# A change to a kernel

A Trainium2 kernel in raw Bass. Each change is traced through the code before it is run; then its result is given, and at the end why.

## The inputs

From the reference program:

~~~python
D_MODEL = 1024
BATCH = 1
SEQ = 256
DEPTH = 1
MIX_WIDTH = D_MODEL
ATT_HEADS = 8
ATT_HEAD_DIM = 64
ATT_W = ATT_HEADS * ATT_HEAD_DIM
ROPE_DIM = ATT_HEAD_DIM // 4
ROPE_THETA = 500000.0
MOBA_BLOCK = 256
MOBA_TOPK = 3
Q_BLOCK = 64
MLSTM_HEADS = 4
MLSTM_QK_DIM = 64
MLSTM_V_DIM = 128
ML_QK_W = MLSTM_HEADS * MLSTM_QK_DIM
ML_V_W = MLSTM_HEADS * MLSTM_V_DIM
MLSTM_CHUNK = 64
D_FF = 4 * D_MODEL
EPS = 1e-6
IN_SPLITS = (ATT_W, ATT_W, ATT_W, ML_QK_W, ML_QK_W, ML_V_W, ML_V_W, MLSTM_HEADS, MLSTM_HEADS)
IN_WIDTH = 3 * ATT_W + 2 * ML_QK_W + 2 * ML_V_W + 2 * MLSTM_HEADS
DEPTH_2 = 2
ATTN_HEADS = 4
HEAD_DIM = 64
ATTN_W = ATTN_HEADS * 2 * HEAD_DIM
ROT_DIM = HEAD_DIM // 4
Q_BLOCK_2 = 128
CONV_W = 512
CONV_K = 31
D_FF_2 = ((int(math.ceil(8 * D_MODEL / 3)) + 255) // 256) * 256
N_BRANCH = 2
Q_OFF = 0
K_OFF = Q_OFF + ATTN_W
V_OFF = K_OFF + ATTN_W
C_OFF = V_OFF + ATTN_W
G_OFF = C_OFF + 2 * CONV_W
N_IN = G_OFF + N_BRANCH * D_MODEL
N_MOD = 6
def setup_inputs(seed=0):
    out = dict(first_inputs(seed))
    for name, value in second_inputs(seed + 1).items():
        if name != "x":
            out[name + "_2"] = value
    return out
def setup_inputs(seed=0):
    import zlib
    import numpy as np
    out = dict(_drawn_inputs(seed))
    spreads = {}
    factors = {'b_igate': 28.357,
     'g_mlstm_out': 3.505,
     'g_mix_post': 3.405,
     'g_mlp_pre': 4.018,
     'g_mlp_post': 4.231,
     'ada_b_2': 3.423,
     'norm1_g_2': 8.0,
     'lambda_q1_2': 6.925,
     'lambda_k1_2': 5.012,
     'subln_g_2': 38.71,
     'dw_conv_b_2': 25.402,
     'conv_ln_g_2': 45.947,
     'conv_ln_b_2': 43.769,
     'norm2_g_2': 8.0,
     'final_g_2': 32.152,
     'lambda_q2_2': 2.698}
    for name, (base, spread) in spreads.items():
        noise = np.random.default_rng([zlib.crc32(name.encode()), seed]).standard_normal(out[name].shape)
        drawn = base * np.exp(spread * noise) if base else spread * noise
        out[name] = __import__('jax').numpy.asarray(drawn.astype(out[name].dtype))
    for name, factor in factors.items():
        out[name] = (out[name] * factor).astype(out[name].dtype)
    return out
~~~

## The kernel

This version passes the check below. Parts that the changes do not touch are left out, as marked.

~~~python
from contextlib import ExitStack
import numpy as np
import concourse.bass as bass
from concourse import mybir
F32 = mybir.dt.float32
F32R = mybir.dt.float32r
I32 = mybir.dt.int32
ALU = mybir.AluOpType
ACT = mybir.ActivationFunctionType
AX = mybir.AxisListType
P = 128
S = 256
# ... lines 13 to 15 left out
GF = 512
GT = GF // P
CK = 4
RING = 3
LEAD = 2
# ... lines 21 to 34 left out
LAYERS = 2
# ... lines 36 to 42 left out
LAMBDA_INIT = [0.8 - 0.6 * float(np.exp(-0.3 * l)) for l in range(LAYERS)]
MAGIC = 1.5 * 2.0 ** 23
TWO_PI = (6.28125, 0.0019350051879882812, 3.0199157663446332e-07)
PI = float(np.float32(np.pi))
# ... lines 47 to 50 left out
def constants():
    c = np.zeros((P, C_ALL), np.float32)
    i = np.arange(P)
    c[:, C_ID:C_ID + P] = np.eye(P)
    half = QK // 8
    freq = 500000.0 ** (-np.arange(0, 2 * half, 2, dtype=np.float32) / np.float32(2 * half))
# ... lines 57 to 61 left out
    tri = np.where(i[None, :] <= i[:, None], 0.0, -1e30)
    c[:, C_ADD:C_ADD + P] = tri
    c[:, C_ADD + 2 * P:C_ADD + 3 * P] = tri
    up = np.where(i[:, None] <= i[None, :], 0.0, -1e30)
# ... lines 66 to 76 left out
class Own:
    def __init__(self, eng, sem, steps):
        self.eng, self.sem, self.steps, self.n, self.last = eng, sem, steps, Tally(), None
# ... lines 80 to 84 left out
    def settle(self):
        self.eng.wait_ge(self.sem(self.last[0]), self.last[1])
def plan(t):
    chunks, groups = [], {}
    def group(name, w, cols, tiles, start=0):
        _, ids = groups.setdefault(name, (len(groups), []))
        for k in range(start, tiles, CK):
            nk = min(CK, tiles - k)
            rows = w[k * P:(k + nk) * P, :]
            parts, at = [], 0
            for lo, n in cols:
                parts.append((at, n, rows[:, lo:lo + n].rearrange("(k p) f -> p k f", p=P)))
                at += n
            ids.append(len(chunks))
            chunks.append((nk, parts))
# ... lines 100 to 108 left out
        group(("down", n), t["w_down"][0], [(n * GF, GF)], 32)
    for l in range(LAYERS):
        w = t["w_in_2"][l]
        for n in (3, 4, 0, 1, 2, 5, 6, 7, 8):
            group((l, "in", n), w, [((n + 3) * 256, 256), ((n + 5) * 256, 256)] if n in (3, 4) else [(n * GF, GF)], KD)
        for branch, w_o in (("attn", t["w_attn_o_2"][l]), ("conv", t["w_conv_o_2"][l])):
            for n in range(2):
                group((l, branch, n), w_o, [(n * GF, GF)], GT)
        for start in (0, CK):
            for n in range(2):
                group((l, "out", n), t["w_out_2"][l], [(n * GF, GF)], start + CK, start)
        for n in range(11):
            group((l, "ffn", n), t["w_ffn_in_2"][l], [(n * 256, 256), (2816 + n * 256, 256)], KD)
        for n in range(2):
            group((l, "down", n), t["w_ffn_out_2"][l], [(n * GF, GF)], 22)
    return chunks, groups
def two_blocks(nc, t, consts, out):
    chunks, groups = plan(t)
    NCH = len(chunks)
    first = {name: ids[0] for name, (_, ids) in groups.items()}
    pieces = LAYERS * ADA_GROUPS * ADA_P
    stages = [(range(first[("in", 2)] + 1, first[("out", 1)] + 1), 1, lambda c: 1.0),
              (range(groups[("out", 0)][1][1], first[(0, "in", 3)]), 5, lambda c: 0.85 if c < first[("down", 0)] else 1.3),
              (range(first[(0, "ffn", 0)], first[(1, "in", 3)]), 6, lambda c: 1.0 if c < first[(0, "down", 0)] else 0.9)]
    ada_between = {first[("up", 0)]: (0, 0, 1), first[(0, "in", 3)]: (0, 4, 1), first[(0, "ffn", 0)]: (0, 5, 1),
                   first[(1, "in", 3)]: (1, 4, 1), first[(1, "ffn", 0)]: (1, 5, 1)}
    later = {(l, q + i) for l, q, count in ada_between.values() for i in range(count)}
    ada_pos, ada_at = [], {}
    for window, count, share in stages:
        until = np.cumsum([share(c) for c in window[:-2]])
        for j in range(count * ADA_P):
            ada_pos.append(window[int(np.searchsorted(until, (j + 0.5) / (count * ADA_P) * until[-1]))])
            l, q = divmod(len(ada_pos) // ADA_P - 1, ADA_GROUPS)
            if j % ADA_P == ADA_P - 1 and (l, q) not in later:
                ada_at[ada_pos[-1] + 1] = l, q, 1
    pack, srcs = {}, [
        ("g_mix_pre", t["g_mix_pre"][0], KD), ("g_mlstm", t["g_mlstm_out"][0], MH), ("g_mix_post", t["g_mix_post"][0], KD),
        ("g_mlp_pre", t["g_mlp_pre"][0], KD), ("g_mlp_post", t["g_mlp_post"][0], KD), ("c", t["c_2"][0], KD),
        ("final", t["final_g_2"], KD)]
    for l in range(LAYERS):
        srcs += [(("norm1", l), t["norm1_g_2"][l], KD), (("norm2", l), t["norm2_g_2"][l], KD), (("subln", l), t["subln_g_2"][l], 1),
                 (("convb", l), t["dw_conv_b_2"][l], GT), (("lng", l), t["conv_ln_g_2"][l], GT), (("lnb", l), t["conv_ln_b_2"][l], GT)]
    NROW = 0
    for name, ap, tiles in srcs:
        pack[name] = (NROW, ap, tiles)
        NROW += tiles
    NMOD = LAYERS * MODS
    landed, count = [], [0] * RING
    for c, (nk, parts) in enumerate(chunks):
        count[c % RING] += 16 * len(parts)
        landed.append(count[c % RING])
    whole = [False] * NCH
    for name, (_, ids) in groups.items():
        for c in ids:
            whole[c] = len(name) == 3 and name[1] in ("attn", "conv")
    splits = list(np.cumsum([not w for w in whole]))
    with ExitStack() as ctx:
        def sb(name, shape, dt=F32, on=ctx):
            return on.enter_context(nc.sbuf_tensor(name, shape, dt))
        def ps(name, shape):
            return ctx.enter_context(nc.psum_tensor(name, shape, F32))
        sems = {}
        def sem(name):
            if name not in sems:
                sems[name] = nc.alloc_semaphore(name)
            return sems[name]
        gate_rows_dram = nc.dram_tensor("gate_rows_dram", [MH, 2 * S], F32).ap()
        mm = ps("mm", [P, 4, GF])
        pa = ps("pa", [P, GF])
        pv = [ps(f"pv{i}", [P, GF]) for i in range(3)]
        raw = sb("raw", [P, RING, CK, GF])
        hi = sb("hi", [P, RING, CK, GF], F32R)
        lo = sb("lo", [P, RING, CK, GF], F32R)
        ada_raw = sb("ada_raw", [P, ADA_RING, ADA_W])
        ada_acc = sb("ada_acc", [P, ADA_ACCS, ADA_W])
        cst = sb("cst", [P, C_ALL])
        x = sb("x", [P, KD, S])
        act_hi = sb("act_hi", [P, KD, S], F32R)
        act_lo = sb("act_lo", [P, KD, S], F32R)
        hf = sb("hf", [P, 4, S])
        sq = sb("sq", [P, KD, S])
        rstd = sb("rstd", [P, 2, S])
        tabs = sb("tabs", [P, 2, 2 * S])
        parT = sb("parT", [P, NROW])
        adabT = sb("adabT", [P, NMOD])
        modT = sb("modT", [P, NMOD])
        convw = sb("convw", [P, LAYERS * GT, TAPS])
        ca = sb("ca", [P, 2, KD])
        cols = sb("cols", [P, 40])
        small = sb("small", [P, 24])
        nlam = sb("nlam", [P, LAYERS])
        mixA = ExitStack()
        qk1 = sb("qk1", [P, KD, S], on=mixA)
        v1 = sb("v1", [P, TT, GF], on=mixA)
        early = ExitStack()
        xin = sb("xin", [P, TT, D], on=early)
        early.close()
        swapped = ExitStack()
        swap1 = sb("swap1", [P, KD, S], on=swapped)
        swapped.close()
        mqk = sb("mqk", [P, 4, S], on=mixA)
        mv = sb("mv", [P, TT, GF], on=mixA)
        mo = sb("mo", [P, 4, S], on=mixA)
        wg = sb("wg", [P, KD, F0 + MH], on=mixA)
        att = ExitStack()
        att_hi = sb("att_hi", [P, 4, S], F32R, on=att)
        att_lo = sb("att_lo", [P, 4, S], F32R, on=att)
        att.close()
        hng = sb("hng", [P, KD, S], on=mixA)
        gbias = sb("gbias", [F0 + MH, 1], on=mixA)
        gate = sb("gate", [4, 8, S], on=mixA)
        acol = sb("acol", [P, TT, 4], on=mixA)
        start = ExitStack()
        rows = sb("rows", [P, P], on=start)
        adab = sb("adab", [P, P], on=start)
        cwr = sb("cwr", [P, LAYERS, GF], on=start)
        posi = sb("posi", [1, 2 * S], I32, on=start)
        posf = sb("posf", [1, 2 * S], on=start)
        lamr = sb("lamr", [1, LAYERS * 2, 2, QK], on=start)
        lamp = sb("lamp", [1, LAYERS * 2, QK], on=start)
        start.close()
        sA = sb("sA", [P, 2, 3 * P], on=mixA)
        pA = sb("pA", [P, 2, 3 * P], on=mixA)
        ptA = sb("ptA", [P, 2, 3 * P], on=mixA)
        bcA = sb("bcA", [P, MH, 2 * S], on=mixA)
        sM = sb("sM", [P, 2, 3 * P], on=mixA)
        pM = sb("pM", [P, 2, 3 * P], on=mixA)
        emA = sb("emA", [P, 2, S], on=mixA)
        lams = sb("lams", [1, 16], on=mixA)
        hmA = qk1[:, 0:2, :]
        mixA.close()
        mixB = ExitStack()
        qk2 = sb("qk2", [P, KD, S], on=mixB)
        v2 = sb("v2", [P, TT, GF], on=mixB)
        gates = sb("gates", [P, 16, S], on=mixB)
        cu = sb("cu", [P, GT, S + TAPS - 1], on=mixB)
        cacc = sb("cacc", [P, GT, S], on=mixB)
        csq = sb("csq", [P, GT, S], on=mixB)
        on = sb("on", [P, GT, S], on=mixB)
        sB = sb("sB", [P, 2, 3 * P], on=mixB)
        pB = sb("pB", [P, 2, 3 * P], on=mixB)
        ptB = sb("ptB", [P, 3 * P], on=mixB)
        hs = sb("hs", [P, ATTN_HEADS, S], on=mixB)
        swap2 = sb("swap2", [P, KD, S], on=mixB)
        mixB.close()
        last = ExitStack()
        outt = sb("outt", [P, TT, D], on=last)
        last.close()
        u_hi = sb("u_hi", [P, 32, S], F32R)
        u_lo = sb("u_lo", [P, 32, S], F32R)
        outf = ada_raw[:, 0:2].rearrange("p a (t s) -> p (a t) s", s=S)
        ident = cst[:, C_ID:C_ID + P]
        ones = cst[:, C_ONE:C_ONE + P]
        def pcols(name):
            at, _, tiles = pack[name]
            return parT[:, at:at + tiles]
        def banks(name):
            g = groups[name][0]
            return mm[:, 2 * (g % 2):2 * (g % 2) + 2, :]
        def tile_of(src, f):
            return src[:, f // 2, (f % 2) * S:(f % 2) * S + S]
        def freed(name):
            g = groups[name][0]
            return f"group_free{g % 2}", g // 2 + 1
        ahead_of_norm = [("out", 1), ("down", 1)] + [(l, stage, 1) for l in range(LAYERS) for stage in ("out", "down")]
        todoA = [(("in", 2), 1)] + [(("in", g), j) for g in (3, 4, 5) for j in range(2)]
        def todoB(l):
            return [((l, "in", g), j) for g in (5, 6, 7, 8) for j in range(2)]
        def out_chunks(l):
            return sorted(groups[(l, "out", 0)][1] + groups[(l, "out", 1)][1])
        filled, heads_at, sums_at, squares_at = Tally(), [], [], []
        last_product = (LAYERS - 1, "down", 1)
        block = ctx.enter_context(nc.Block())
        @block.sync
        def _(sp):
            sp.dma_start(cst[:, 0:C_ADD], consts[:, 0:C_ADD]).then_inc(sem("squares_loaded"), 16)
            for half in range(2):
                f = slice(half * D // 2, (half + 1) * D // 2)
                for tt in range(TT):
                    sp.dma_start(xin[:, tt, f], t["x"][0, tt * P:tt * P + P, f]).then_inc(sem(f"x_loaded{half}"), 16)
            sp.dma_start(posi[0:1, 0:S], t["positions"]).then_inc(sem("pos_loaded"), 16)
            sp.dma_start(posi[0:1, S:2 * S], t["positions_2"]).then_inc(sem("pos_loaded"), 16)
            j = 0
            for c, (nk, parts) in enumerate(chunks):
                while j < pieces and ada_pos[j] + 3 == c:
                    i, k = j // ADA_P, j % ADA_P
                    if j >= ADA_RING:
                        sp.wait_ge(sem("ada_used"), j - ADA_RING + 1)
                    src = t["ada_w_2"][i // ADA_GROUPS, k * P:(k + 1) * P, i % ADA_GROUPS * ADA_W:(i % ADA_GROUPS + 1) * ADA_W]
                    sp.dma_start(ada_raw[:, j % ADA_RING, :], src).then_inc(sem(f"ada_loaded{j % ADA_RING}"), 16)
                    j += 1
                if c >= RING:
                    if whole[c - RING]:
                        sp.wait_ge(sem("mm_done"), c - RING + 1)
                    else:
                        sp.wait_ge(sem("lo_done"), int(splits[c - RING]))
                if c == 2:
                    sp.dma_start(cst[:, C_ADD:], consts[:, C_ADD:]).then_inc(sem("const_loaded"), 16)
                for at, w, src in parts:
                    sp.dma_start(raw[:, c % RING, 0:nk, at:at + w], src).then_inc(sem(f"raw_loaded{c % RING}"), 16)
            for i in range(4):
                kh, tt = i // TT, i % TT
                sp.wait_ge(sem(f"out_ready{kh}"), tt + 1)
                f = slice(kh * GF, kh * GF + GF)
                sp.dma_start(out[0, tt * P:tt * P + P, f], outt[:, tt, f]).then_inc(sem("stored"), 16)
            sp.wait_ge(sem("stored"), 64)
        @block.tensor
        def _(pe):
            n = Tally()
            def bank(i):
                used = n.seen(f"bank{i}")
                n(f"bank{i}")
                if used:
                    pe.wait_ge(sem(f"bank{i}_free"), used)
                return pa if i == "a" else pv[i]
            def full(ins, i):
                ins.then_inc(sem(f"bank{i}_full"), 1)
                filled(i)
            def wait(name, by=1):
                pe.wait_ge(sem(name), n(name, by))
            def products(slot, acts):
                if len(acts) == 1:
                    return ((raw[:, slot], acts[0]),)
                a_hi, a_lo = acts
                return (hi[:, slot], a_hi), (lo[:, slot], a_hi), (hi[:, slot], a_lo)
            def tile_products(b0, slot, kk, k, tiles, acts, ends, which=range(3)):
                pairs = products(slot, acts)
                for f in tiles:
                    o = mm[:, b0 + f // 2, (f % 2) * S:(f % 2) * S + S]
                    fs = slice(f * P, f * P + P)
                    for i, (w, a) in enumerate(pairs):
                        if i in which:
                            ins = pe.matmul(o, w[:, kk, fs], a[:, k, :], start=(k == 0 and i == 0 and f % 2 == 0),
                                            stop=(ends and i == len(pairs) - 1), skip_group_check=True)
                return ins
            def begin(name, j):
                g, ids = groups[name]
                c = ids[j]
                if j == 0 and g >= 2:
                    pe.wait_ge(sem(f"group_free{g % 2}"), g // 2)
                if whole[c]:
                    pe.wait_ge(sem(f"raw_loaded{c % RING}"), landed[c])
                else:
                    pe.wait_ge(sem("lo_done"), int(splits[c]))
            def chunk(name, j, *acts, token_major=False, ready=None, per=1):
                g, ids = groups[name]
                c = ids[j]
                nk = chunks[c][0]
                begin(name, j)
                b0 = 2 * (g % 2)
                for kk in range(nk):
                    k = CK * j + kk
                    if ready == "norm_ready":
                        wait("norm_hi_ready")
                        tile_products(b0, c % RING, kk, k, range(GT), acts, False, (0, 1))
                        wait("norm_ready")
                        ins = tile_products(b0, c % RING, kk, k, range(GT), acts, j == len(ids) - 1 and kk == nk - 1, (2,))
                        continue
                    if ready and k % per == 0:
                        wait(ready)
                    ends = j == len(ids) - 1 and kk == nk - 1
                    if token_major:
                        for tt in range(TT):
                            tok = slice(tt * P, tt * P + P)
                            for i, (w, a) in enumerate(products(c % RING, acts)):
                                ins = pe.matmul(mm[:, b0 + tt, :], a[:, k, tok], w[:, kk, :], start=(k == 0 and i == 0),
                                                stop=(ends and i == 2), skip_group_check=True)
                    elif not (name in ahead_of_norm and j == len(ids) - 1):
                        ins = tile_products(b0, c % RING, kk, k, range(GT), acts, ends)
                if name in ahead_of_norm and j == len(ids) - 1:
                    for tiles, done in (((0, 1), "half_done"), ((2, 3), None)):
                        for kk in range(nk):
                            if kk == nk - 1 and done is None:
                                if name == last_product:
                                    wait("sq_added")
                                    n("sq_ready", 2)
                                    token_sums((0,))
                                else:
                                    sums_of_added()
                            ins = tile_products(b0, c % RING, kk, CK * j + kk, tiles, acts, kk == nk - 1)
                        if done:
                            ins.then_inc(sem(done), 1)
                ins.then_inc(sem("mm_done"), 1)
                if c in ada_at:
                    ada_sums(c, ada_at)
            def ada_sums(c, where, part=None):
                l, q, count = where[c]
                for a in range(count) if part is None else (part,):
                    i = l * ADA_GROUPS + q + a
                    pe.wait_ge(sem("ada_used"), (i + 1) * ADA_P)
                    b = bank(2) if a == 0 else pv[2]
                    for f in range(ADA_T):
                        to = a * ADA_T + f
                        ins = pe.matmul(b[:, to:to + 1], ada_acc[:, i % ADA_ACCS, f * P:(f + 1) * P], ones[:, 0:1], start=(to == 0), stop=True,
                                        skip_group_check=True)
                    if a == count - 1:
                        full(ins, 2)
            def product(name, *acts, **kw):
                for j in range(len(groups[name][1])):
                    chunk(name, j, *acts, **kw)
            def sum_squares():
                bank("a")
                for pair in range(KD // 2):
                    wait("sq_ready")
                    for k in (2 * pair, 2 * pair + 1):
                        ins = pe.matmul(pa[:, 0:S], ones, sq[:, k, :], start=(k == 0), stop=(k == KD - 1))
                full(ins, "a")
            def token_sums(tiles):
                for k in tiles:
                    for tt in range(TT):
                        ins = pe.matmul(bank("a")[:, tt:tt + 1] if (k, tt) == (0, 0) else pa[:, tt:tt + 1], sq[:, k, tt * P:tt * P + P],
                                        ones[:, 0:1], start=(k == 0 and tt == 0), stop=(k == KD - 1), skip_group_check=True)
                return ins
            def sums_of_added():
                bank("a")
                wait("sq_added")
                pe.matmul(pa[:, 0:S], ones, sq[:, 0, :], start=True, stop=False)
                n("sq_ready", 2)
            def sum_squares_late(last=((6,), (7,))):
                for tiles in ((4, 5),) + last:
                    wait("sq_ready")
                    for k in tiles:
                        ins = pe.matmul(pa[:, 0:S], ones, sq[:, k, :], start=False, stop=(k == KD - 1))
                full(ins, "a")
            def keep_warm(count=WARM, i=1):
                if n.seen(f"bank{i}"):
# ... lines 435 to 465 left out
            for j in range(4):
# ... lines 467 to 470 left out
                for a, k in enumerate((2 * j, 2 * j + 1)):
# ... lines 472 to 489 left out
            for i in range(LAYERS * GT):
# ... lines 491 to 495 left out
            full(pe.matmul(bank(2)[:, 0:LAYERS], ones[0:1, :], lams[0:1, 8:8 + LAYERS], start=True, stop=True), 2)
# ... lines 497 to 521 left out
            def out_pieces(half, ks):
                name = ("out", half)
                g, ids = groups[name]
                for k in ks:
# ... lines 526 to 530 left out
                    ins = tile_products(2 * (g % 2), ids[j] % RING, kk, k, range(GT), ((att_hi, att_lo), (act_hi, act_lo))[j], k == KD - 1)
# ... lines 532 to 561 left out
            for h, (half, ks) in enumerate(((1, (1,)), (0, (3,)), (1, (2,)), (1, (3,)))):
# ... lines 563 to 592 left out
            for l in range(LAYERS):
# ... lines 594 to 602 left out
                def heads_out(half, ks):
# ... lines 604 to 609 left out
                    for k in ks:
                        ins = tile_products(2 * (g % 2), ids[0] % RING, k, k, range(GT), (on,), k == GT - 1)
# ... lines 612 to 651 left out
                if l < LAYERS - 1:
# ... lines 653 to 667 left out
            for tiles in ((4, 5), (6,), (7,)):
                wait("sq_ready")
                ins = token_sums(tiles)
# ... lines 671 to 673 left out
        def _(act):
            a = Own(act, sem, "act_step")
            n = Tally()
            def wait(name, by=1):
                act.wait_ge(sem(name), n(name, by))
# ... lines 679 to 681 left out
            def split(c):
                if c >= NCH or whole[c]:
                    return
                act.wait_ge(sem(f"raw_loaded{c % RING}"), landed[c])
                if c >= RING:
                    act.wait_ge(sem("mm_done"), c - RING + 1)
                nk = chunks[c][0]
                a(act.activation(hi[:, c % RING, 0:nk, :], raw[:, c % RING, 0:nk, :], ACT.Copy), "hi_done")
            def steps(name):
                for c in groups[name][1]:
                    split(c + LEAD)
# ... lines 693 to 733 left out
            def high_of_norm(src, shift=None, tiles=range(KD)):
                for k in tiles:
# ... lines 736 to 738 left out
            def high(src, dst, ready, done, scale=1.0):
                wait(ready)
                a(act.activation(dst, src, ACT.Copy, scale=scale), done)
            def exps(u, s, p):
                wait("max_ready")
                i = u % 2
                for q, (lo_, hi_) in enumerate(((0, P), (P, 3 * P))):
# ... lines 746 to 749 left out
            for r, ap, tiles in list(pack.values())[::2]:
                act.dma_start(rows[r:r + tiles, :], ap.rearrange("(r p) -> r p", p=P)).then_inc(sem("params_loaded"), 16)
# ... lines 752 to 760 left out
            high_of_norm(lambda k: hng[:, k, :], tiles=range(0, 4))
            split(1)
            high_of_norm(lambda k: hng[:, k, :], tiles=range(4, KD))
            split(groups[("in", 0)][1][0] + LEAD)
# ... lines 765 to 768 left out
            split(groups[("in", 0)][1][1] + LEAD)
            evacuate(("in", 0), qk1[:, 0:4, :])
            split(groups[("in", 1)][1][0] + LEAD)
            wait("angles_ready")
            a(act.activation(tabs[:, :, :], tabs[:, :, :], other(ACT.Sin)), "tables_ready")
            split(groups[("in", 1)][1][1] + LEAD)
            evacuate(("in", 1), qk1[:, 4:8, :])
            log_tables()
            split(groups[("in", 2)][1][0] + LEAD)
# ... lines 778 to 806 left out
            for i in range(UNITS):
                if i < len(todoA):
                    name, j = todoA[i]
                    split(groups[name][1][j] + LEAD)
# ... lines 811 to 824 left out
                if i < len(todoA) and j == 1:
                    if name[1] == 2:
                        evacuate(name, v1[:, :, :])
                    elif name[1] == 3:
                        evacuate(name, mqk[:, :, :])
                    elif name[1] == 4:
# ... lines 831 to 834 left out
            split(groups[("out", 0)][1][0] + LEAD)
            high(hf[:, 1, :], att_hi[:, MH - 1, :], "of_ready", "act_hi_ready")
            for h in range(MH):
# ... lines 838 to 843 left out
                if h == 2:
                    split(groups[("out", 1)][1][0] + LEAD)
# ... lines 846 to 855 left out
            def post_norm(stage):
                wait("half_done")
# ... lines 858 to 863 left out
            split(groups[("out", 0)][1][1] + LEAD)
            first_squares("out", pcols("g_mix_post"))
            split(groups[("out", 1)][1][1] + LEAD)
# ... lines 867 to 880 left out
            for g in range(1, 9):
                ids = groups[("up", g) if g < 8 else ("down", 0)][1]
                split(ids[0] + LEAD)
                square_up(g - 1)
                for c in ids[1:]:
                    split(c + LEAD)
            for c in groups[("down", 1)][1]:
                split(c + LEAD)
# ... lines 889 to 891 left out
            for l in range(LAYERS):
# ... lines 893 to 921 left out
                for i in range(UNITS):
# ... lines 923 to 926 left out
                    split(groups[name][1][j] + LEAD)
                    if i % 2 == 0:
                        wait("r_ready")
                        for q, (lo_, hi_) in enumerate(((0, P), (P, 3 * P))):
# ... lines 931 to 954 left out
                        k = slice(2 * pair, 2 * pair + 2)
                        high(gates[:, k, :], act_hi[:, k, :], "mixed_ready", "mixed_hi_ready", scale=0.5)
                for c in out_chunks(l):
                    split(c + LEAD)
                squares_early()
                squares_late((l, "out", 1))
                rstd_from(D, 0, 0)
                high_of_norm(lambda k: hf[:, k % 4, :], shift=modT[:, l * MODS + 3 * KD:l * MODS + 4 * KD])
                for g in range(11):
                    steps((l, "ffn", g))
                    a(act.activation(sq[:, 0:2, :], complete((l, "ffn", g))[:, 0, :], other(ACT.Silu)), "silu_gate_ready")
                    high(sq[:, 4:6, :], u_hi[:, 2 * g:2 * g + 2, :], "u_f32_ready", "u_hi_ready")
                steps((l, "down", 0))
                for c in groups[(l, "down", 1)][1]:
                    split(c + LEAD)
                    if c == groups[(l, "down", 1)][1][0]:
                        squares_early()
                squares_late((l, "down", 1))
            rstd_from(D, 0, 1, TT)
            a.settle()
            for tt, i in enumerate((1, "a")):
                a(act.activation(outt[:, tt, GF:], full(i)[:], ACT.Copy, scale=rstd[:, 1, tt:tt + 1]), "out_ready1")
        @block.gpsimd
        def _(pool):
            p = Own(pool, sem, "pool_step")
            for r, ap, tiles in list(pack.values())[1::2]:
                pool.dma_start(rows[r:r + tiles, :], ap.rearrange("(r p) -> r p", p=P)).then_inc(sem("more_params_loaded"), 16)
            pairs = lamr[:].rearrange("o (l c) i d -> o l c i d", c=2)
            for i, name in enumerate(("lambda_q1_2", "lambda_k1_2", "lambda_q2_2", "lambda_k2_2")):
                for l in range(LAYERS):
                    pool.dma_start(pairs[0:1, l, i // 2, i % 2, :], t[name][l:l + 1, :]).then_inc(sem("lam_loaded"), 16)
            p(pool.memset(wg[:, :, :], 0.0))
            p.settle()
            for r, col, bias in ((0, 3072, "b_igate"), (F0, 3072 + MH, "b_fgate")):
                pool.dma_start(wg[:, :, r:r + MH], t["w_in"][0, :, col:col + MH].rearrange("(k p) f -> p k f", p=P)).then_inc(sem("gate_weights_loaded"), 16)
                pool.dma_start(gbias[r:r + MH, :], t[bias].rearrange("o h -> h o")).then_inc(sem("gate_weights_loaded"), 16)
            def swap_dims(qk, swap, name):
                pool.wait_ge(sem(freed(name)[0]), freed(name)[1])
                g, half = name[-1], QK // 8
                k = slice(4 * g, 4 * g + 4)
                for h in range(2):
                    for dst, src in ((QK * h, QK * h + half), (QK * h + half, QK * h)):
                        pool.dma_start(swap[dst:dst + half, k, :], qk[src:src + half, k, :]).then_inc(sem(f"swapped{g}"), 16)
            pool.wait_ge(sem("x_tiles_ready"), 4)
            p(pool.memset(swap1[:, :, :], 0.0))
            p.settle()
            for g in (0, 1):
                swap_dims(qk1, swap1, ("in", g))
            for l in range(LAYERS):
                last = ("down", 1) if l == 0 else (l - 1, "down", 1)
                pool.wait_ge(sem("mm_done"), groups[last][1][-1] + 1)
                p(pool.memset(swap2[:, :, :], 0.0))
                p.settle()
                for g in (0, 1):
                    swap_dims(qk2, swap2, (l, "in", g))
        @block.vector
        def _(dve):
            v = Own(dve, sem, "dve_step")
            n = Tally()
            def wait(name, by=1):
                dve.wait_ge(sem(name), n(name, by))
            def full(i):
                wait(f"bank{i}_full")
                return pv[i]
            def link(ins, name=None, value=None):
                v(ins, name, value)
                v.settle()
            def split(c):
                if c >= NCH or whole[c]:
                    return
                dve.wait_ge(sem("hi_done"), int(splits[c]))
                nk = chunks[c][0]
                v(dve.tensor_tensor(lo[:, c % RING, 0:nk, :], raw[:, c % RING, 0:nk, :], hi[:, c % RING, 0:nk, :].bitcast(F32),
                                    ALU.subtract), "lo_done")
            def ada_columns(c):
                for where in (ada_at, ada_between):
                    if c in where:
                        l, q, count = where[c]
                        mc = slice(l * MODS + q * ADA_T, l * MODS + (q + count) * ADA_T)
                        link(dve.tensor_tensor(modT[:, mc], full(2)[:, 0:count * ADA_T], adabT[:, mc], ALU.add), "bank2_free")
            def ada_piece(j):
                i = j // ADA_P
                acc = ada_acc[:, i % ADA_ACCS, :]
                dve.wait_ge(sem(f"ada_loaded{j % ADA_RING}"), 16 * (j // ADA_RING + 1))
                k = j % ADA_P
                w = ada_raw[:, j % ADA_RING, :]
                if k == 0:
                    link(dve.tensor_scalar(acc, w, ca[:, 1, 0:1], None, ALU.mult), "ada_used")
                else:
                    link(dve.scalar_tensor_tensor(out=acc, in0=w, scalar=ca[:, 1, k:k + 1], in1=acc, op0=ALU.mult, op1=ALU.add), "ada_used")
            def advance(c):
                split(c + LEAD)
                ada_columns(c - 1)
                for j in range(pieces):
                    if ada_pos[j] == c:
                        ada_piece(j)
            def steps(name):
                for c in groups[name][1]:
                    advance(c)
            def complete(name):
                dve.wait_ge(sem("mm_done"), groups[name][1][-1] + 1)
                return banks(name)
            def low(src, d_hi, d_lo, hi_done, done, scale=None, shift=None):
                wait(hi_done)
                h = d_hi.bitcast(F32)
                if scale is not None:
                    ins = dve.scalar_tensor_tensor(out=d_lo, in0=src, scalar=scale, in1=h, op0=ALU.mult, op1=ALU.subtract)
                elif shift is not None:
                    ins = dve.scalar_tensor_tensor(out=d_lo, in0=src, scalar=shift, in1=h, op0=ALU.add, op1=ALU.subtract)
                else:
                    ins = dve.tensor_tensor(d_lo, src, h, ALU.subtract)
                v(ins, done)
            def normalise(gain, slot, dst, shift=None, between=None):
                wait("rstd_ready")
                def low_part(k):
                    low(dst(k), act_hi[:, k, :], act_lo[:, k, :], "norm_hi_ready", "norm_ready",
                        shift=shift[:, k:k + 1] if shift is not None else None)
                pending = []
                for k in range(KD):
                    if between is not None and k == 4:
                        for j in pending:
                            low_part(j)
                        pending = []
                        between()
                    if k >= 4:
# ... lines 1080 to 1099 left out
            def softmax_max(u, s):
                b = full(0)
                i = u % 2
                for q, (lo_, hi_) in enumerate(((0, P), (P, 3 * P))):
# ... lines 1104 to 1108 left out
            def rope(qk, swap, blk, names):
                wait(f"swapped{'qk'.index(names)}", 64)
# ... lines 1111 to 1118 left out
            def reduce_angles(i, ang):
                tmp, r = hf[:, 0, :], hf[:, 1, :]
                link(dve.tensor_scalar(tmp, ang, 1.0 / (2.0 * np.pi), MAGIC, ALU.mult, ALU.add))
                link(dve.tensor_scalar(tmp, tmp, MAGIC, None, ALU.subtract))
# ... lines 1123 to 1149 left out
            split(groups[("in", 0)][1][0] + LEAD)
# ... lines 1151 to 1154 left out
            wait("lam_loaded", 16 * 4 * LAYERS)
# ... lines 1156 to 1158 left out
            for l in range(LAYERS):
                v(dve.tensor_scalar(cols[:, 36 + l:37 + l], pcols(("subln", l)), 1.0 - LAMBDA_INIT[l], None, ALU.mult))
            for c in groups[("in", 0)][1]:
                ada_columns(c - 1)
                if c != groups[("in", 0)][1][0]:
                    split(c + LEAD)
            v(dve.tensor_scalar(convw[:], full(2)[:, 0:32 * LAYERS * GT].rearrange("p (i j) -> p i j", j=32)[:, :, 0:TAPS], 0.5, None, ALU.mult), "bank2_free")
            wait("lam_exps_ready")
            e = lams[0:1, 4:8].rearrange("o (l c) -> o l c", c=2)
            link(dve.tensor_tensor(lams[0:1, 8:10], e[:, :, 1], e[:, :, 0], ALU.subtract))
# ... lines 1169 to 1179 left out
            link(dve.tensor_copy(nlam[:], full(2)[:, 0:LAYERS]), "bank2_free")
            advance(groups[("in", 2)][1][0])
            rope(qk1, swap1, 0, "k")
            def gate_rows():
                wait("softplus_ready")
                link(dve.scalar_tensor_tensor(out=gate[:, 3, :], in0=gate[:, 1, :], scalar=0.0, in1=gate[:, 2, :], op0=ALU.min, op1=ALU.subtract))
                link(dve.tensor_tensor_scan(gate[:, 4, :], gate[:, 3, :], gate[:, 7, :], 0.0, ALU.add, ALU.add))
                link(dve.tensor_tensor(gate[:, 5, :], gate[:, 0, :], gate[:, 4, :], ALU.subtract))
                link(dve.tensor_tensor_scan(gate[:, 6, :], gate[:, 5, :], gate[:, 5, :], 0.0, ALU.max, ALU.max))
                link(dve.tensor_scalar(gate[:, 2, :], gate[:, 6, :], -1.0, None, ALU.mult))
                link(dve.tensor_tensor(gate[:, 3, :], gate[:, 2, :], gate[:, 4, :], ALU.subtract))
# ... lines 1191 to 1269 left out
            split(groups[("out", 0)][1][0] + LEAD)
# ... lines 1271 to 1284 left out
            split(groups[("out", 1)][1][0] + LEAD)
# ... lines 1286 to 1302 left out
                link(dve.tensor_tensor(x[:, k, :], x[:, k, :], hf[:, f, :], ALU.add), "x_ready")
            def post_norm(stage, gain, low_part=None):
                wait("rstd_ready")
                n("half_done")
# ... lines 1307 to 1311 left out
                        if low_part and pair:
                            low_part(2 * pair - 2)
                            v.settle()
                    else:
                        scaled_tile(stage, gain, 2 * pair)
                        if low_part:
                            low_part(2 * pair - 2)
                        scaled_tile(stage, gain, 2 * pair + 1)
                    add_pair(pair)
                    if low_part and pair:
                        low_part(2 * pair - 1)
            def low_of_x(k):
                low(x[:, k, :], act_hi[:, k, :], act_lo[:, k, :], "norm_hi_ready", "norm_ready", scale=pcols("g_mlp_pre")[:, k:k + 1])
            advance(groups[("out", 0)][1][1])
            add_squares(2)
            advance(groups[("out", 1)][1][1])
            post_norm("out", pcols("g_mix_post"), low_of_x)
            low_of_x(KD - 2)
            low_of_x(KD - 1)
            wait("sq_ready", 4)
            v(dve.tensor_tensor(sq[:, 0:2, :], sq[:, 0:2, :], sq[:, 2:4, :], ALU.add))
            link(dve.tensor_tensor(sq[:, 4:6, :], sq[:, 4:6, :], sq[:, 6:8, :], ALU.add))
            v(dve.tensor_tensor(sq[:, 0:2, :], sq[:, 0:2, :], sq[:, 4:6, :], ALU.add), "sq_added")
            def relu_up(g):
                src = complete(("up", g)).rearrange("p b (a s) -> p (b a) s", a=2)
                if g == 0:
                    wait("rstd_ready")
                link(dve.scalar_tensor_tensor(out=sq[:, 0:4, :], in0=src, scalar=0.0, in1=rstd[:, 1:2, :].to_broadcast([P, GT, S]),
                                              op0=ALU.max, op1=ALU.mult), *freed(("up", g)))
                dve.sem_inc(sem("relu_ready"), 1)
            def low_up(g):
                k = slice(4 * g, 4 * g + 4)
                low(sq[:, 4:8, :], u_hi[:, k, :], u_lo[:, k, :], "u_hi_ready", "u_ready")
                v.settle()
            steps(("up", 0))
            for g in range(1, 9):
                ids = groups[("up", g) if g < 8 else ("down", 0)][1]
                relu_up(g - 1)
                advance(ids[0])
                low_up(g - 1)
                for c in ids[1:]:
                    advance(c)
            for c in groups[("down", 1)][1]:
                advance(c)
                if c == groups[("down", 1)][1][0]:
                    add_squares(2)
            post_norm("down", pcols("g_mlp_post"))
            n("sq_ready", 4)
            def update(name, half, gain):
                src = banks(name)
                for f in range(GT):
                    if half and f == 0:
                        wait("half_done")
                    elif half and f == 2:
                        if name[1] == "out":
                            add_squares(3)
                        complete(name)
                    elif f == 0:
                        complete(name)
                    k = GT * half + f
                    ins = dve.scalar_tensor_tensor(out=x[:, k, :], in0=tile_of(src, f), scalar=gain[:, k:k + 1], in1=x[:, k, :],
                                                   op0=ALU.mult, op1=ALU.add)
                    v(ins, *(freed(name) if f == GT - 1 else ("x_ready",) if half and f == 2 else ()))
                    if f % 2 and not (half and f == 3):
                        v.settle()
                        dve.sem_inc(sem("x_ready"), 1)
            for l in range(LAYERS):
                mod = [modT[:, l * MODS + i * KD:l * MODS + (i + 1) * KD] for i in range(6)]
                gain1, gate1, gain2, gate2 = (cols[:, 8 * i:8 * i + 8] for i in range(4))
                v(dve.scalar_tensor_tensor(out=gain1, in0=mod[1], scalar=1.0, in1=pcols(("norm1", l)), op0=ALU.add, op1=ALU.mult))
                link(dve.tensor_scalar(gate1, mod[2], 1.0, None, ALU.add))
                normalise(gain1, 1, lambda k: hf[:, k % 4, :], shift=mod[0])
                steps((l, "in", 3))
                link(dve.memset(cu[:, :, 0:TAPS - 1], 0.0))
                conv = conv_work(l)
                def gated(part):
                    name, value = freed((l, "in", 3 + part))
                    dve.wait_ge(sem(name), value)
                    k = slice(2 * part, 2 * part + 2)
                    u = cu[:, k, TAPS - 1:]
                    link(dve.scalar_tensor_tensor(out=u, in0=csq[:, k, :], scalar=1.0, in1=u, op0=ALU.add, op1=ALU.mult))
                def taps(count):
                    for _ in range(count):
                        next(conv, None)
                for i, c in enumerate(sum((groups[(l, "in", g)][1] for g in (4, 0, 1, 2)), [])):
                    if i in (5, 7):
                        rope(qk2, swap2, 1, "q" if i == 5 else "k")
                    advance(c)
                    if i == 0:
                        gated(0)
                    taps(TAPS_AT_IN[i])
                    if i == 2:
                        gated(1)
                softmax_max(0, sB)
                def probs2(i):
                    c = i % 2
                    wait("exp_done", 2)
                    r = small[:, 14 + 2 * c:16 + 2 * c]
                    link(dve.reciprocal(r, small[:, 6 + 2 * c:8 + 2 * c]), None if c else "r_ready")
                    if c:
                        link(dve.tensor_scalar(r, r, nlam[:, l:l + 1], None, ALU.mult))
                        wait("first_scaled", 2)
                        for q, (lo_, hi_) in enumerate(((0, P), (P, 3 * P))):
                            pc = pB[:, c, lo_:hi_]
                            v(dve.scalar_tensor_tensor(out=pc, in0=pc, scalar=r[:, q:q + 1], in1=pB[:, 0, lo_:hi_], op0=ALU.mult, op1=ALU.add),
                              "probs_ready" if q else None)
                def add_channels(src, name):
                    v.settle()
                    link(dve.tensor_tensor(hf[:, 0:2, :], src[:, 0:2, :], src[:, 2:4, :], ALU.add))
                    v(dve.tensor_tensor(hf[:, 0, :], hf[:, 0, :], hf[:, 1, :], ALU.add), name)
                def heads_normed(h):
# ... lines 1423 to 1447 left out
                link(dve.tensor_tensor(cacc[:], cacc[:], hf[:, 2:3, :].to_broadcast([P, GT, S]), ALU.subtract), "centred")
# ... lines 1449 to 1483 left out
                for half in range(2):
# ... lines 1485 to 1493 left out
                    if l == LAYERS - 1:
# ... lines 1495 to 1522 left out
~~~

## The check

Each version is built for the chip and then run in the instruction-level simulator with its race detector on. The run must end, and the outputs must be finite and agree with the reference within bounds. A version can fail by a data race, a semaphore race, a deadlock, NaN or inf, wrong values, a read of memory that it has not written, or a refusal by the build. The simulator fills memory that was never written with NaN and refuses most reads of bytes that still belong to an earlier tile.

## Change 1, to the kernel above

~~~diff
--- before.py
+++ after.py
@@ -376,7 +376,8 @@
                     elif not (name in ahead_of_norm and j == len(ids) - 1):
                         ins = tile_products(b0, c % RING, kk, k, range(GT), acts, ends)
                 if name in ahead_of_norm and j == len(ids) - 1:
-                    for tiles, done in (((0, 1), "half_done"), ((2, 3), None)):
+                    by_layer = len(name) == 3
+                    for tiles, done in (((0, 1), "half_done"), ((2,), "third_done"), ((3,), None)) if by_layer else (((0, 1), "half_done"), ((2, 3), None)):
                         for kk in range(nk):
                             if kk == nk - 1 and done is None:
                                 if name == last_product:
@@ -1365,6 +1366,8 @@
                     elif half and f == 2:
                         if name[1] == "out":
                             add_squares(3)
+                        wait("third_done")
+                    elif half and f == 3:
                         complete(name)
                     elif f == 0:
                         complete(name)
~~~

### Trace

1. The diff has two hunks.
   - PE, `chunk`: for names of length 3 in `ahead_of_norm`, the last chunk's tile loop goes from `(0, 1)`, `(2, 3)` to `(0, 1)`, `(2,)`, `(3,)`. A new semaphore `third_done` is raised after tile 2. PSUM `mm` is written.
   - DVE, `update`: at `half and f == 2` the wait on `mm_done` becomes `wait("third_done")`. `complete(name)` moves to `f == 3`. PSUM `mm` is read and `x` is updated.

2. Which names are affected? `ahead_of_norm` holds `("out", 1)` and `("down", 1)`, of length 2, which keep the old pairs, and `(l, "out", 1)` and `(l, "down", 1)` for l = 0, 1. So four chunks raise `third_done`, giving values 1 to 4.

3. Do the counts match? `ins.then_inc(sem(done), 1)` stays inside `if done:`, after the kk loop, so it sits on tile 2's last matmul. `mm_done` still sits on tile 3's last matmul. `wait` in DVE takes the next value of its own tally, one per `update` call with half = 1. The calls fall in omitted lines, but each printed visit to f == 2 takes one value in order, beside the `half_done` wait that precedes it. Only PE increments it, and TensorE matmuls complete in program order. No ambiguous increment appears.

4. Could the new split deadlock? With `done is None`, only tile 3 reaches `sums_of_added()` or `token_sums((0,))`, at kk = nk - 1. For "out", DVE calls `add_squares(3)` before `wait("third_done")`, and tile 2 no longer depends on `sq_added`. PE therefore reaches `third_done` unaided, then takes `sq_added` and finishes tile 3. For "down" the third wait is likewise earlier than the old completion wait. `sums_of_added` is still executed once, because only one of the three entries has None. No cycle is formed in the printed lines.

5. Are accumulation bits or values disturbed? `start=(k == 0 and i == 0 and f % 2 == 0)` has k = CK * j + kk. For `(l, "out", 1)` the chunks are k = 0..3 and 4..7, so the last has nk = 4 and k ≥ 4. For down, 22 tiles give five chunks of 4 and one of 2, so the last has k = 20, 21. No start flag is raised there. Each tile still gets all its kk products, and tile 2 is numerically complete at `third_done`.

6. Which bank does each tile use? The output is `mm[:, b0 + f // 2, (f % 2) * S:(f % 2) * S + S]`, and `mm` is [128, 4, 512] fp32, so index b is one 2 KiB bank. With b0 = 0, tiles 0 and 1 are in bank 0, columns 0:256 and 256:512. Tiles 2 and 3 are both in bank 1. With b0 = 2 they share bank 3. The old handoff `half_done` fell exactly on the bank boundary; the new one falls inside a bank.

7. Can DVE read tile 2 while PE writes tile 3? DVE after `third_done` runs `scalar_tensor_tensor(... in0=tile_of(src, f) ...)` with f = 2: bank b0 + 1, columns 0:256, all partitions. PE after tile 2 issues tile 3 into bank b0 + 1, columns 256:512. For out, kk = 0, 1, 2 go without a wait; then `sq_added`, one ones-matmul into `pa`, and kk = 3. For down, kk = 0 follows at once, then kk = 1.

8. Does `sq_added` order them? DVE's `add_squares(3)` precedes its f = 2 read, so the signal releases PE's last products at about the moment DVE begins reading. Nothing in PE waits for the f = 2 read: its `x_ready` increment is not among the PE waits between tile 2 and tile 3. The bytes are disjoint, so no value is overwritten. The Trainium skill's page "PSUM — Partial Sum Buffer" states that a TensorE write and a VectorE read in one bank and quadrant at once raise `PSUM_COLLISION`, even at disjoint columns. Both accesses cover all four quadrants. The suspicion stands.

9. Does the f = 3 side close? `complete(name)` waits for `mm_done`, after the final PE write; `freed(name)` still follows the f = 3 read. That part is ordered.

10. Forecast: semaphore counts, values and progress hold. The fault met first is the unordered sharing of bank b0 + 1 by PE's tile 3 writes and DVE's tile 2 read, first at `(0, "out", 1)`. A data race by PSUM bank conflict is expected; the doubt is whether disjoint columns in one bank are caught.

Verdict before the run: it fails with a data race (chance of passing: 25 in 100).

### Result

The version failed with a data race.

~~~text
PsumBankConflict: PSUM bank conflict (core 0): DVE READ(mm) and the earlier PE WRITE(mm) both use PSUM bank 1, partitions 0-31, and nothing orders them: the earlier instruction is PE instruction #3515 and engine DVE is only synchronized with PE instructions through #3506.
Prior Instruction I-4486 :  PE Matmult out=[dt.float32@mm_set+768:[[2048, 128], [1, 256]]] in=[dt.float32r@act_lo_set+1536:[[2048, 128], [1, 256]], dt.float32r@hi_set+3456:[[6144, 128], [1, 128]]] start_tensor_calc=False stop_tensor_calc=False tile_size=(128, 128) tile_position=(0, 0) 
Current Instruction I-11710 : DVE TensorScalarPtr wait:S[third_done]>=1 out=[dt.float32@x_set+1536:[[2048, 128], [1, 256]]] in=[dt.float32@mm_set+512:[[2048, 128], [1, 256]], dt.float32@cols_set+14:[[40, 128], [1, 1]], dt.float32@x_set+1536:[[2048, 128], [1, 256]]] op0=AluOpType.mult reverse0=False op1=AluOpType.add reverse1=False apply_transpose=False is_tensor_scalar_addr=False is_scalar_tensor_tensor=True is_tensor_tensor_scan=False negate_second_output=False  update:S[x_ready]++1
~~~

## Trying a fix

Steps 7 and 8 found it. PE #3515 writes `mm_set+768`, tile 3 at kk = 2; the DVE read at `mm_set+512` is tile 2, ordered only through #3506 by `third_done`. Both are bank 1. Tile 3 must wait for that read.

~~~diff
--- before.py
+++ after.py
@@ -390,4 +390,6 @@
                         if done:
                             ins.then_inc(sem(done), 1)
+                        if done == "third_done":
+                            wait("third_read")
                 ins.then_inc(sem("mm_done"), 1)
                 if c in ada_at:
@@ -1375,6 +1377,6 @@
                     ins = dve.scalar_tensor_tensor(out=x[:, k, :], in0=tile_of(src, f), scalar=gain[:, k:k + 1], in1=x[:, k, :],
                                                    op0=ALU.mult, op1=ALU.add)
-                    v(ins, *(freed(name) if f == GT - 1 else ("x_ready",) if half and f == 2 else ()))
-                    if f % 2 and not (half and f == 3):
+                    v(ins, *(freed(name) if f == GT - 1 else ("third_read",) if half and f == 2 else ()))
+                    if f == 1 or (half and f == 2) or (f == 3 and not half):
                         v.settle()
                         dve.sem_inc(sem("x_ready"), 1)
~~~

`third_read` rises when the tile 2 read completes, and PE waits for it before tile 3, so bank b0 + 1 has one user at a time. `x_ready` keeps its count, now raised after `settle`. The new risk is a cycle: DVE must reach f = 2 on `third_done` alone, and every layer stage must go through `update`, which left-out lines likely do. A pass is expected. Chance of passing: 85 in 100.

The patched version passed the check.

The run confirms that the added wait removes the conflict and that no deadlock follows; the patched version was not run on a chip. It cures the fault and keeps the early read of tile 2, but gives up overlapping that read with tile 3's matmuls. "on `third_done` alone" is too narrow: f = 0 waits for `half_done`, and "out" runs `add_squares(3)` first. That every stage goes through `update` was a guess at left-out lines.

## Why change 1 failed

Conflicts go by bank and quadrant, whatever the columns: so says the message, and so says the Trainium skill's PSUM page. Before the change, `((2, 3), None)` and `complete(name)` at f = 2 protected these lines, since DVE entered the bank only after PE's last write. The same page reports the error for a TensorE write and a VectorE read that overlap in time even at disjoint columns, and says that colliding readers mostly get wrong data, so a chip would be harmed when the two coincide (not run).

The trace in hindsight. The forecast was right, and steps 6 to 8 decided it. Step 8's remark that DVE's `add_squares(3)` releases PE's last products rests on a left-out body. It is not needed: the blamed write comes ahead of the `sq_added` wait. Step 7 leaves out that "down" also waits for `sq_added`, before kk = 1; its kk = 0 writes come ahead of that wait. Step 3 likewise places the `update` calls in left-out lines. The result settles step 10's doubt: disjoint columns in one bank are caught.

To carry over. When a completion signal is moved earlier so that VectorE can read part of a matmul group's output, check that the producer stays out of the whole PSUM bank in those quadrants until the read is done, not only out of the columns that are read.
